# A change to a kernel

A Trainium2 kernel in raw Bass. Each change is traced through the code before it is run; then its result is given, and at the end why.

## The inputs

From the reference program:

~~~python
D_MODEL = 1024
BATCH = 1
SEQ = 256
DEPTH = 2
GRID_W = 64
CTX_LEN = 256
HEAD_DIM = 64
N_SLOTS = D_MODEL // HEAD_DIM
CONV_CH = D_MODEL // 2
CONV_W = 3
NA_HEADS = N_SLOTS // 2
NA_ROWS = 8
NA_COLS = 16
SWA_HEADS = N_SLOTS // 2
SWA_KV_HEADS = max(1, SWA_HEADS // 4)
SWA_WINDOW = 128
BLOCK = 128
DIFF_HEADS = N_SLOTS // 4
D_FF = 256 * math.ceil(8 * D_MODEL / 3 / 256)
N_EXPERTS = 8
TOP_K = 2
D_FF_EXPERT = D_FF // 2
ROPE_THETA = 10000.0
EPS = 1e-6
NEG = -1e30
N_EVEN = (DEPTH + 1) // 2
N_ODD = DEPTH // 2
NA_W = NA_HEADS * HEAD_DIM
EV_Q = 3 * CONV_CH + NA_W
EV_KV = 2 * NA_W
EV_OUT = CONV_CH + NA_W
C_Q = SWA_HEADS * HEAD_DIM
C_KV = SWA_KV_HEADS * HEAD_DIM
D_QK = DIFF_HEADS * 2 * HEAD_DIM
D_V = DIFF_HEADS * 2 * HEAD_DIM
OD_Q = C_Q + D_QK
OD_KV = 2 * C_KV + D_QK + D_V
OD_OUT = C_Q + D_V
DEPTH_2 = 1
A_HEAD_DIM = 64
A_HEADS_PER_GROUP = 4
A_GROUPS = ((128, 1), (512, 4), (2048, 16))
A_HEADS = A_HEADS_PER_GROUP * len(A_GROUPS)
B_HEADS = 8
B_NOPE = 64
def setup_inputs(seed=0):
    out = dict(first_inputs(seed))
    for name, value in second_inputs(seed + 1).items():
        if name != "x":
            out[name + "_2"] = value
    return out
def setup_inputs(seed=0):
    import zlib
    import numpy as np
    out = dict(_drawn_inputs(seed))
    spreads = {}
    factors = {'ev_q_g': 8.0,
     'ev_k_g': 8.0,
     'ev_rpb': 8.0,
     'od_cq_g': 8.0,
     'od_ck_g': 8.0,
     'od_sink': 8.0,
     'od_dq_g': 8.0,
     'od_dk_g': 5.448,
     'od_lam_q1': 3.032,
     'od_lam_k2': 5.406,
     'b_gate_2': 8.0,
     'mla_q_norm_2': 3.251,
     'od_subln_g': 3.112}
    for name, (base, spread) in spreads.items():
        noise = np.random.default_rng([zlib.crc32(name.encode()), seed]).standard_normal(out[name].shape)
        drawn = base * np.exp(spread * noise) if base else spread * noise
        out[name] = jnp.asarray(drawn.astype(out[name].dtype))
    for name, factor in factors.items():
        out[name] = (out[name] * factor).astype(out[name].dtype)
    return out
~~~

## The kernel

This version passes the check below. Parts that the changes do not touch are left out, as marked.

~~~python
import math
from contextlib import ExitStack
import numpy as np
import concourse.bass as bass
from concourse import mybir
F32 = mybir.dt.float32
R32 = mybir.dt.float32r
U32 = mybir.dt.uint32
I32 = mybir.dt.int32
ALU = mybir.AluOpType
ACT = mybir.ActivationFunctionType
AX = mybir.AxisListType
D = 1024
NEG = -1e30
EPS = 1e-6
LAM_INIT = 0.8 - 0.6 * math.exp(-0.3 * 1)
KT = D // 128
(IDN, SEL, ROPC, ROPS, RAC, RAS, RMC, RMS, COLM, IOT, REV, NCORE) = (
# ... lines 19 to 25 stand in the diff
    "ev_w_in": (1, 1024, 3072), "ev_conv_w": (1, 3, 512), "ev_q_g": (1, 64), "ev_k_g": (1, 64),
    "ev_rpb": (1, 8, 15, 31), "ev_w_out": (1, 1024, 1024), "ffn_w1": (1, 1024, 2816),
    "ffn_w3": (1, 1024, 2816), "ffn_w2": (1, 2816, 1024), "od_w_in": (1, 1024, 2304),
    "od_cq_g": (1, 64), "od_ck_g": (1, 64), "od_sink": (1, 8), "od_dq_g": (1, 64),
# ... lines 30 to 36 left out
    "norm_mlp_pre_2": (1024,), "w_ff1_2": (1024, 4096), "w_ff2_2": (4096, 1024),
    "norm_mlp_post_2": (1024,),
}
def constants():
# ... lines 41 to 48 stand in the diff
    ang = (pos[:, :, None] * inv).astype(f).reshape(256, 32)
    inva = (f(500000.0) ** (-(np.arange(8, dtype=f) * f(2.0) / f(16)))).astype(f)
    anga = (t.astype(f)[:, None] * inva).astype(f)
    invm = (f(10000.0) ** (-(np.arange(16, dtype=f) * f(2.0) / f(32)))).astype(f)
# ... lines 53 to 56 left out
            c[:, base_c + i * w:base_c + (i + 1) * w] = np.cos(a[i * 128:(i + 1) * 128])
            c[:, base_s + i * w:base_s + (i + 1) * w] = np.sin(a[i * 128:(i + 1) * 128])
    col = np.arange(64)
    c0 = np.clip(col - 8, 0, 48)
# ... lines 61 to 67 stand in the diff
    masks = [dist <= 128]
    for dil in (1, 4, 16):
        masks.append((dist % dil == 0) & (dist // dil <= 64))
    for n, m in enumerate(masks):
        m = np.where(m, 0.0, NEG).astype(f)
        for i in range(2):
            at = SWAM + n * 512 + i * 256
            c[:, at:at + 256] = m[i * 128:(i + 1) * 128]
# ... lines 76 to 79 left out
class Tok:
    def __init__(self, eng):
        self.eng, self.used, self.sem, self.val = eng, False, None, None
class Queue:
# ... lines 84 to 86 left out
    def __call__(self, fn, *waits, dma=None):
        t = Tok(self.name)
        self.cur.append((self.wanted(waits), fn, t, dma))
# ... lines 90 to 92 left out
    def wanted(self, waits):
        ws, todo = [], list(waits)
# ... lines 95 to 102 left out
    def mark(self):
        m = []
        self.cur.append(m)
        return m
# ... lines 107 to 119 left out
    def number(self, sem):
        n = 0
        for _, _, t, dma in walk(self.items):
            if t.used and dma is None:
                n += 1
                t.sem, t.val = sem, n
    def emit(self, eng, flag, items=None, seen=None):
        seen = {} if seen is None else seen
        for x in self.items if items is None else items:
# ... lines 129 to 131 left out
            if isinstance(x, Branch):
                steps = {}
                for _, _, t, dma in walk(x.items):
                    sm, v, by = (dma[0], dma[1], 16) if dma else (t.sem, t.val, 1)
# ... lines 136 to 138 left out
                for w in x.waits:
                    eng.wait_ge(w.sem, w.val)
# ... lines 141 to 149 left out
            ws, fn, t, dma = x
            for w in ws:
                if w.eng == self.name == "pe":
                    continue
                if seen.get(id(w.sem), 0) < w.val:
                    eng.wait_ge(w.sem, w.val)
                    seen[id(w.sem)] = w.val
            ins = fn(eng)
            if t.used and dma is None:
                ins.then_inc(t.sem, 1)
# ... lines 160 to 168 left out
class Slot:
    def __init__(self, ap, sem=None):
        self.ap, self.sem, self.n, self._free, self.held = ap, sem, 0, [], False
    @property
    def free(self):
        return self._free
    @free.setter
    def free(self, toks):
        self._free, self.held = toks, False
class Ring:
    def __init__(self, slots):
        self.slots, self.at = slots, 0
    def take(self, hold=True):
        s = self.slots[self.at % len(self.slots)]
        self.at += 1
        assert not (hold and s.held)
        s.held = hold
        return s
def build(nc, I, cst_d, scr_d, out_d, stage):
    ctx = ExitStack()
    with ctx:
        _build(nc, ctx, I, cst_d, scr_d, out_d, stage)
def _build(nc, ctx, I, cst_d, scr_d, out_d, stage):
    def sb(name, cols, dt=F32):
        return ctx.enter_context(nc.sbuf_tensor(name, [128, cols], dt))
    def sem(name):
        return ctx.enter_context(nc.semaphore(name))
    pe, act, dve, pool, sp = (Queue(n) for n in ("pe", "act", "dve", "pool", "sp"))
    engines = {"pe": pe, "act": act, "dve": dve, "pool": pool, "sp": sp}
    def dma(q, out, in_, s, count, *waits):
        q(lambda e: e.dma_start(out, in_).then_inc(s, 16), *waits, dma=(s, count))
        d = Tok("dma")
        d.sem, d.val = s, count
        return d
# ... lines 203 to 205 left out
    def finish(flag=None):
        while open_phases:
            open_phases[-1].close()
        return _finish(nc, ctx, engines, h_t, hready, out_d, s_out, dma, sem, flag)
    cst = sb("cst", NCORE)
# ... lines 211 to 230 stand in the diff
    s_vec = sem("s_vec")
    s_h = sem("s_h")
    s_scr = sem("s_scr")
    s_bias = sem("s_bias")
    s_out = sem("s_out")
    s_l1 = sem("s_l1")
    s_b2 = sem("s_b2")
    class Phase:
        count = 0
        def __init__(self):
# ... lines 241 to 243 left out
            self.name = f"ph{Phase.count}_"
            self.n = 0
        def __call__(self, cols, dt=F32, parts=128):
            self.n += 1
            return self.stack.enter_context(nc.sbuf_tensor(f"{self.name}{self.n}", [parts, cols], dt))[:, :]
        def pair(self, cols):
            return self(cols, R32), self(cols, R32)
        def slots(self, n, cols, dt=F32):
            return Ring([Slot(self(cols, dt)) for _ in range(n)])
# ... lines 253 to 287 stand in the diff
        d = dve(lambda e: e.tensor_tensor(lo, src, hi.bitcast(F32), ALU.subtract), a, *waits)
        return [a, d]
    def sub(x, *idx):
        return tuple(y[idx] for y in x)
# ... lines 292 to 296 left out
    def mm(out, lhsT, rhs, start, stop, *waits):
        return pe(lambda e: e.matmul(out, lhsT, rhs, start=start, stop=stop), *waits)
    def tr(out, in_, *waits):
        p = in_.shape[0]
        return pe(lambda e: e.transpose(out, in_, cst[0:p, IDN:IDN + p]), *waits)
    def tt(q, out, a, b, op, *waits):
        return q(lambda e: e.tensor_tensor(out, a, b, op), *waits)
# ... lines 304 to 309 left out
    def af(out, in_, func, *waits, bias=None, scale=None, accum=None):
# ... lines 311 to 318 left out
    def copy(q, out, in_, *waits):
        if q is act:
            return af(out, in_, ACT.Copy, *waits)
        return q(lambda e: e.tensor_copy(out, in_), *waits)
# ... lines 323 to 335 left out
    rows = {}
    at = 0
    vec_loads = []
    for name, src, n in (
        ("c", I["c"][0], 8), ("cc", I["c_ctx"], 8), ("n1a", I["norm1_g"][0], 8), ("n1b", I["norm1_g"][1], 8),
        ("n2a", I["norm2_g"][0], 8), ("n2b", I["norm2_g"][1], 8), ("mixpre", I["norm_mix_pre_2"], 8),
        ("mlppre", I["norm_mlp_pre_2"], 8), ("conv", I["ev_conv_w"][0].rearrange("a b -> (a b)"), 12),
        ("qn", I["mla_q_norm_2"], 4), ("kvn", I["mla_kv_norm_2"], 2), ("sub", I["od_subln_g"][0], 1),
    ):
        rows[name] = at
        vec_loads.append((vr1[at:at + n, :], src.rearrange("(a b) -> a b", b=128)))
        at += n
    for name in ("ev_q_g", "ev_k_g"):
        rows[name] = at
        for j in range(2):
            vec_loads.append((vr1[at:at + 1, 64 * j:64 * j + 64], I[name]))
        at += 1
    vec_loads.append((vr2[0:96, :], I["ada_b"].rearrange("l (a b) -> (l a) b", b=128)))
    load(act, cst[:, :], cst_d[:, 0:NCORE], s_small, c_small)
    for n, (o, i_) in enumerate(vec_loads):
        c_vec[0] += 16
        t_vec = dma(act, o, i_, s_vec, c_vec[0], z_vr)
    t_cst = load(act, SM[0:1, 0:1], cst_d[0:1, 0:1], s_small, c_small)
# ... lines 359 to 438 stand in the diff
        t = ts(dve, ss, ss, 1.0 / w, ALU.mult, EPS, ALU.add, *waits)
        return tt(pool, ss, ss, EXPO[:, 0:1].broadcast_to([128, n]) if n > 1 else EXPO[:, 0:1], ALU.pow, t, z_e)
    def norm_T(tiles, ready, xs, tmps, group, out, col0, *waits):
        toks = []
        for t in range(2):
            ss = SS[:, t:t + 1]
            x = xs.take()
            a = af(x.ap, tiles[t], ACT.Square, ready[t], *waits, x.free, ssf[t], accum=ss)
            r = rstd(ss, 1, D, a)
# ... lines 448 to 452 left out
        for k0 in range(0, KT, 2):
# ... lines 454 to 460 left out
            for k in range(k0, k0 + 2):
# ... lines 462 to 465 left out
                else:
                    fr.append(ts(dve, o_, i_, sc(k), ALU.mult, sh(k), ALU.add, p, gt, tm.free, *waits))
            b.free = [fr[-1]]
            e = parts(v3(tm.ap, 2), sub(out, slice(None), slice(k0, k0 + 2), slice(col0, col0 + 256)), fr, *waits)
# ... lines 470 to 479 left out
    def head_norm(src, nh, hd, dst, ready, ss, sq, *waits):
        w = nh * hd
        a = af(sq[:, 0:w], src, ACT.Square, ready, *waits)
# ... lines 483 to 485 left out
        t2 = tt(dve, dst.rearrange("p (h d) -> p h d", d=hd), src.rearrange("p (h d) -> p h d", d=hd),
                ss[:, 0:nh].rearrange("p (h o) -> p h o", o=1).broadcast_to([128, nh, hd]), ALU.mult, r, *waits)
        return t2
    def attention(units, P, PT, after, filler=()):
# ... lines 490 to 493 left out
        def scores(u):
            u["P"] = []
            for i, (qs, keys) in enumerate(u["qk"]):
                b = ring5.take()
                at = 0
# ... lines 499 to 505 left out
                at = 0
# ... lines 507 to 558 left out
    def residual(dst, ps, g, tmp, *waits):
        t = tt(dve, tmp, ps, g, ALU.mult, *waits)
        t2 = tt(pool, dst, dst, tmp, ALU.add, t, *waits)
        return t, t2
    def proj(x, nt, K, src, n, ready, banks, last=True):
        bs = [banks.take() for _ in range(nt)]
        kc = 2048 // n
        for k0 in range(0, K, kc):
            m = min(kc, K - k0)
            w, tw, s = wload(src[k0 * 128:(k0 + m) * 128, :], m, n)
# ... lines 569 to 577 left out
    def feat(x, src, f0, m, ntok, ready, banks):
        w, tw, s = wload(src[:, f0 * 128:(f0 + m) * 128], KT, m * 128)
        per = 512 // ntok
        res = []
        for j in range(m):
            if j % per == 0:
                b = banks.take()
            o = (j % per) * ntok
            for k in range(KT):
                p = mm3(b.ap[:, o:o + ntok], sub(w, slice(None), k, slice(j * 128, (j + 1) * 128)),
                        sub(x, slice(None), k, slice(0, ntok)), k == 0, k == KT - 1, tw, ready, b.free)
            if j % per == per - 1 or j == m - 1:
                res.append((b, p))
        s.free = [p]
        return res
    hready = [t_h] * 4
    def out_proj(w_src, yT, yready, nt, gate, gtok, tmps, tmpfree):
        ends = [None] * nt
        for half in range(2):
            for t, (b, p) in enumerate(proj(yT, nt, KT, w_src[:, half * 512:half * 512 + 512], 512, yready, ring6)):
                tm = tmps[(half * nt + t) % len(tmps)]
                g = gate[:, (t // 2) * D + half * 512:(t // 2) * D + half * 512 + 512]
                t1, t2 = residual(h_t[t][:, half * 512:half * 512 + 512], b.ap[:, :], g, tm.ap, p, gtok, tm.free,
                                  tmpfree, hready[t])
                b.free = [t1]
                tm.free = [t2]
# ... lines 604 to 615 stand in the diff
    L0 = Phase()
    QT, KTT, V = L0(2048), L0(2048), L0(2048)
    YC = v3(L0.pair(2048), 4)
    BREV = (L0(2048), L0(2048))
    LA = Phase()
    AT4 = v3(LA.pair(4096), KT)
    XS = LA.slots(2, 1024)
    TM = LA.slots(3, 512)
# ... lines 624 to 626 left out
    dep = [r_sh1["t"], r_sc1["t"]]
    g0 = mod_group("n1a", sh1, sc1, 0, dep)
    g1 = mod_group("n1a", sh1, sc1, 1, dep)
    a_ready = norm_T(h_t[0:2], hready[0:2], XS, TM, g0, AT4, 0, fz) + \
        norm_T(h_t[2:4], hready[2:4], XS, TM, g1, AT4, 256, fz)
    z_rp = pool(lambda e: e.memset(RP, 0.0), fz)
    t_rp = dma(pool, RP[0:120, 48:79], I["ev_rpb"][0].rearrange("h r c -> (h r) c"), s_scr, 16, z_rp)
    t_sc = dma(pool, scr_d[:, :], RP[0:120, :], s_scr, 32, t_rp)
    nb = 0
    for i in range(2):
        for rr in range(2):
            for h in range(8):
                src = bass.AP(tensor=scr_d.tensor, offset=(h * 15 + 7 - 2 * i - rr) * 128,
# ... lines 640 to 654 left out
    for which in range(3):
        res = proj(AT4, 4, KT, I["ev_w_in"][0, :, 1536 + which * 512:2048 + which * 512], 512, a_ready, ring8)
        for t, (b, p) in enumerate(res):
# ... lines 658 to 671 left out
            dst = (QT3, KT3)[which][:, :, t * 128:(t + 1) * 128]
            src = b2.ap[:, :].rearrange("p (c t) -> p c t", c=4)
# ... lines 674 to 681 left out
    for jj in range(2):
        ps = [feat(AT4, I["ev_w_in"][0, :, c0:c0 + 512], 2 * jj, 2, 512, a_ready, ring8) for c0 in (512, 1024, 0)]
        for j in (2 * jj, 2 * jj + 1):
# ... lines 685 to 693 left out
            e3 = ts(dve, cv3, CU3[:, :, 0:256], VT[:, rows["conv"] + j:rows["conv"] + j + 1], ALU.mult, None, None,
                    e2, t_vt, cvfree[j % 3])
            e4 = stt(cv3, CU3[:, :, 1:257], VT[:, rows["conv"] + 4 + j:rows["conv"] + 5 + j], cv3, ALU.mult, ALU.add, e3)
            e5 = stt(cv3, CU3[:, :, 2:258], VT[:, rows["conv"] + 8 + j:rows["conv"] + 9 + j], cv3, ALU.mult, ALU.add, e4)
# ... lines 698 to 700 left out
            e7 = parts(CV, sub(YC, slice(None), j), e6)
# ... lines 702 to 704 left out
    LA.close()
    LB = Phase()
    YNT = v3(LB.pair(2048), 4)
    P = [LB(512) for _ in range(4)]
# ... lines 709 to 717 stand in the diff
    y_ready = []
    def finish_tile(bank, den, tok, nh, hd, yslot, dstT, at, *waits):
        rd = dve(lambda e: e.reciprocal(den, den), tok, *waits)
        e = tt(dve, yslot.ap[:, 0:nh * hd].rearrange("p (h d) -> p h d", d=hd),
               bank.ap[:, 0:nh * hd].rearrange("p (h d) -> p h d", d=hd),
               den.rearrange("p (h o) -> p h o", o=1).broadcast_to([128, nh, hd]), ALU.mult, rd, yslot.free, *waits)
        bank.free = [e]
        return to_T(yslot, e, nh * hd // 128, dstT, at, *waits)
    def to_T(yslot, e, nchunk, dst, at, *waits):
        b = ring5.take()
        for c in range(nchunk):
            t = tr(b.ap[:, c * 128:(c + 1) * 128], yslot.ap[:, c * 128:(c + 1) * 128], e, b.free)
        yslot.free = [t]
        src = b.ap[:, 0:nchunk * 128].rearrange("p (c t) -> p c t", c=nchunk)
        r = parts(src, sub(dst, slice(None), slice(0, nchunk), slice(at, at + 128)), t, *waits)
        b.free = r
        return r
    for t in range(4):
        ob = oring.take(False)
        ofree = list(ob.free)
        for h in range(8):
# ... lines 739 to 752 left out
            units.append(dict(skew=True, qk=[(q, keys)], v=v, o=ob.ap[:, h * 64:(h + 1) * 64], neg=[NEGM[:, n_:n_ + 1]],
                              den=[DEN[:, n_:n_ + 1]], pre=[qk_done, t_bm], done=done,
                              ofree=(lambda ob=ob, h=h: ob.free if h == 0 else None)))
    attention(units, P, PTb, f1, fill)
    f2 = fence()
    out_proj(I["ev_w_out"][0], [sub(YC, slice(None), k) for k in range(4)] + [sub(YNT, slice(None), k) for k in range(4)],
             [conv_done, y_ready], 4, GBC, [r_g1["t"]], TMPS, f2)
# ... lines 760 to 768 stand in the diff
    L0.close()
    LF = Phase()
    AT4 = v3(LF.pair(4096), KT)
    LX = Phase()
    XS, TM = LX.slots(2, 1024), LX.slots(3, 512)
    gr = [mod_group("n2a", sh2, sc2, v, dep) for v in range(2)]
    a_ready = norm_T(h_t[0:2], hready[0:2], XS, TM, gr[0], AT4, 0, f3) + \
        norm_T(h_t[2:4], hready[2:4], XS, TM, gr[1], AT4, 256, f3)
    f4 = fence()
    LX.close()
    HID = v3(LF.pair(11 * 512), 11)
# ... lines 780 to 791 stand in the diff
                r1[j][0].free = [e1]
                e2 = tt(dve, th.ap, sl.ap, r3[j][0].ap[:, :], ALU.mult, e1, r3[j][1], th.free, f4)
                r3[j][0].free = [e2]
                sl.free = [e2]
                e3 = parts(th.ap, sub(HID, slice(None), f0_ + j), e2, hfree)
                th.free = e3
                hid_ready[f0_ + j] = e3
# ... lines 799 to 805 stand in the diff
                                  GBC[:, (t // 2) * D + half * 512:(t // 2) * D + half * 512 + 512],
                                  tm.ap, p, r_g2["t"], tm.free, hready[t], f4)
                b.free = [t1]
                tm.free = [t2]
# ... lines 810 to 837 stand in the diff
    MSK = A3(512)
    GAIN = A3(256)
    LV = A3(256)
    SNK = A3(8)
    c_l1 = [0]
    for i, nm in enumerate(("od_cq_g", "od_ck_g", "od_dq_g", "od_dk_g")):
        c_l1[0] += 16
        dma(act, GAIN[:, i * 64:(i + 1) * 64], I[nm].broadcast_to([128, 64]), s_l1, c_l1[0], f5)
    for i, nm in enumerate(("od_lam_q1", "od_lam_k1", "od_lam_q2", "od_lam_k2")):
        c_l1[0] += 16
        dma(act, LV[:, i * 64:(i + 1) * 64], I[nm].broadcast_to([128, 64]), s_l1, c_l1[0], f5)
# ... lines 849 to 851 left out
    dma(act, SUBG, I["od_subln_g"].broadcast_to([128, 128]), s_l1, c_l1[0] - 16, f5)
    dma(act, SNK, I["od_sink"].broadcast_to([128, 8]), s_l1, c_l1[0], f5)
    c_l1[0] += 16
    t_l1 = dma(act, MSK, cst_d[:, SWAM:SWAM + 512], s_l1, c_l1[0], f5)
# ... lines 856 to 882 left out
    AT4 = v3(A3.pair(4096), KT)
    LX = Phase()
    XS, TM = LX.slots(2, 1024), LX.slots(3, 512)
    dep = [r_sh1["t"], r_sc1["t"]]
    gr = [mod_group("n1b", sh1, sc1, v, dep) for v in range(2)]
    a_ready = norm_T(h_t[0:2], hready[0:2], XS, TM, gr[0], AT4, 0, f5) + \
# ... lines 889 to 894 left out
    XN = Ring([Slot(A3(512)) for _ in range(2)])
    XR = Ring([Slot(A3(512)) for _ in range(3)])
    XT = Ring([Slot(A3(512)) for _ in range(2)])
# ... lines 898 to 900 left out
    def rope(x, g, i, nh, dst, tmp, ready, *waits):
# ... lines 902 to 904 left out
        a = tt(dve, dst.rearrange("p (h f) -> p h f", h=nh), x.rearrange("p (h f) -> p h f", h=nh), tc, ALU.mult,
               ready, t_tab, *waits)
        for r_ in range(2):
            tsv = TS5[:, g, i, :, r_, :].rearrange("p (o q) f -> p o q f", o=1).broadcast_to([128, nh, 2, 16])
            b = tt(pool, t4[:, :, :, r_, :], x4[:, :, :, 1 - r_, :], tsv, ALU.mult, ready, t_tab, *waits)
        return tt(dve, dst, dst, tmp, ALU.add, a, b)
    def qkv_unit(b, at, w, g, t, p, dst3, dup):
# ... lines 912 to 914 left out
        ss.free = sq.free = [n_]
# ... lines 916 to 922 left out
        xn.free = [r]
# ... lines 924 to 930 left out
        src = xt if dup else xr
        for c in range(nc_):
            tp = tr(b2.ap[:, c * 128:(c + 1) * 128], src.ap[:, c * 128:(c + 1) * 128], r, b2.free)
        xr.free = [tp]
        xt.free = xt.free + [tp]
        e = copy(either(), dst3[:, 0:nc_, t * 128:(t + 1) * 128],
                 b2.ap[:, 0:nc_ * 128].rearrange("p (c t) -> p c t", c=nc_), tp, f6)
        b2.free = [e]
# ... lines 939 to 958 left out
    f7 = fence()
    P = [XN.slots[0].ap, XN.slots[1].ap, XR.slots[0].ap, XR.slots[1].ap]
    PTb = [XT.slots[0].ap, XT.slots[1].ap]
    yn_slots = [Slot(SQ.slots[0].ap), Slot(SQ.slots[1].ap)]
    units = []
# ... lines 964 to 987 left out
    for t in range(2):
        ob = oring.take(False)
        for h in range(4):
# ... lines 991 to 996 left out
            def done(tok, t=t, h=h, ob=ob):
                if h == 3:
                    ys = yn_slots[t % 2]
                    ss, sq = ssn.take(), dslots[0]
                    e = head_norm(ob.ap[:, :], 4, 128, ys.ap, tok, ss.ap, sq.ap, ys.free, ss.free, sq.free, f7)
# ... lines 1002 to 1004 left out
                           SUBG.rearrange("p (o f) -> p o f", o=1).broadcast_to([128, 4, 128]), ALU.mult, e, t_sub)
                    y_ready.append(to_T(ys, e, 4, sub(YT, slice(None), slice(4, 8)), t * 128))
            units.append(dict(qk=qk, v=v, o=ob.ap[:, h * 128:(h + 1) * 128],
                              neg=[NEGM[:, n_:n_ + 1], NEGM[:, n_ + 1:n_ + 2]],
# ... lines 1009 to 1015 stand in the diff
    if stage == 3:
        return finish()
    f9 = fence()
    A3.close()
    M = Phase()
    XSP = [M.pair(1024) for _ in range(2)]
    CM = M(NMOE)
    GATE, SELM, RANK = M(16), M(16), M(16)
    RW = M(64).rearrange("p (k e) -> p k e", k=KT)
    LG, MX, IX = M(16), M(16), M(16)
    IXu, FLG = M(16, U32), M(2, I32)
    MACC = [M(1024) for _ in range(2)]
    s_rw = sem("s_rw")
    dma(act, CM, cst_d[:, NCORE:NCORE + NMOE], s_rw, 16, f9)
    t_rw = dma(act, RW, I["moe_router"][0].rearrange("(k p) e -> p k e", p=128), s_rw, 32, f9)
    LX = Phase()
    XS = LX.slots(2, 1024)
    XT32 = LX(2048).rearrange("p (k t) -> p k t", k=KT)
# ... lines 1034 to 1043 left out
    a_ready = []
# ... lines 1045 to 1053 left out
        b.free = [e]
# ... lines 1055 to 1061 left out
    b.free = [e]
# ... lines 1063 to 1084 left out
    mm(b.ap[:, 0:8], up, SELM[:, 0:8], True, True, gate_t, b.free, t_rw)
    mm(b.ap[:, 8:16], up, SELM[:, 8:16], True, False)
    mm(b.ap[:, 8:16], on, SELM[:, 0:8], False, True)
    mm(b.ap[:, 16:24], on, SELM[:, 0:8], True, False)
    p = mm(b.ap[:, 16:24], on, SELM[:, 8:16], False, True)
    t_rank = copy(dve, RANK, b.ap[:, 0:16], p, f9)
    cntv = b.ap[:, 16:24]
    m = dve(lambda e_: e_.tensor_reduce(MX[:, 7:8], cntv, AX.X, ALU.max), p, gate_t)
    m2 = ts(dve, FLG[:, 0:1], MX[:, 7:8], float(CAP), ALU.is_gt, None, None, m)
    b.free = [t_rank, m]
    f10 = fence()
    LX.close()
    PM = [v3(M(1024, R32), 8) for _ in range(2)]
    XG = v3(M.pair(1024), KT)
    TMG = M.slots(2, 512)
    SIL, HD = M.slots(2, 512), M.slots(2, 512)
# ... lines 1101 to 1112 stand in the diff
    onehot = {}
    def make_onehot(base, free):
        for ex in range(8):
            for t in range(2):
                c = t * 8 + ex
                src = CM[:, IOTS:IOTS + 128]
# ... lines 1119 to 1124 left out
                onehot[ex, t] = ts(dve, PM[t][:, ex, :], src, rk, ALU.is_equal, SELM[:, c:c + 1], ALU.mult, t_rank, q,
                                   free, m2)
    SHR = M(16)
    def gather(ex):
        b = ring8.take()
# ... lines 1130 to 1133 left out
        b.free = [e]
# ... lines 1135 to 1156 left out
    def hidden(ex, f0_, fw, ready):
        b1, b3 = ring8.take(), ring8.take()
        for k0 in (0, 4):
            for nm, b in (("moe_w1", b1), ("moe_w3", b3)):
                w, tw, s_ = wload(I[nm][0, ex, k0 * 128:(k0 + 4) * 128, f0_:f0_ + fw], 4, fw)
# ... lines 1162 to 1169 left out
        b1.free = [e1]
        e2 = tt(dve, hd.ap[:, 0:fw], sl.ap[:, 0:fw], b3.ap[:, 0:fw], ALU.mult, e1, p, hd.free, f10)
        b3.free = [e2]
        sl.free = [e2]
# ... lines 1174 to 1179 left out
        hd.free = [p]
        r = parts(b.ap[:, 0:fw].rearrange("p (k n) -> p k n", k=n),
                  sub(HT, slice(None), slice(f0_ // 128, f0_ // 128 + n)), p, HTf)
        b.free = r
        return r
    def scatter(ex, pt, pte, yr):
        for t in range(2):
            for half in range(2):
# ... lines 1188 to 1191 left out
                dst = MACC[t][:, hs]
# ... lines 1193 to 1199 left out
        pt.free = [p]
        YPf[:] = [p]
    CH = ((0, 512), (512, 512), (1024, 384))
    def experts():
        nxt = gather(0)
        late = None
        for ex in range(8):
            pt, pte, ready = nxt
# ... lines 1208 to 1216 left out
            for k0 in range(0, 11, 2):
                m_ = min(2, 11 - k0)
                w, tw, s_ = wload(I["moe_w2"][0, ex, k0 * 128:(k0 + m_) * 128, :], m_, 1024)
# ... lines 1220 to 1231 left out
            for half in range(2):
                r = parts(yb[half].ap[:, :], sub(YP, slice(None), slice(half * 512, half * 512 + 512)), p, YPf)
# ... lines 1234 to 1237 left out
    make_onehot(0, f10)
    experts()
    del ahead[:]
    fb = fence()
    for q in (pe, act, dve, sp):
        q.branch(m2)
    make_onehot(CAP, fb)
    experts()
    for q in (pe, act, dve, sp):
        q.join()
    del ahead[:]
    fb = fence()
    for t in range(2):
# ... lines 1251 to 1258 stand in the diff
    S = Phase()
    PG = S(1024)
    BG = GBC
    dma(act, BG[0:1, :], I["b_gate_2"].rearrange("(o n) -> o n", o=1), s_b2, 16, f11)
    t_b2 = dma(act, PG, I["norm_mix_post_2"].rearrange("(o n) -> o n", o=1).broadcast_to([128, D]), s_b2, 32, f11)
    GA = [S(2048) for _ in range(2)]
    QA = v3(S(6 * 256), 6)
    KA = v3(S(6 * 256), 6)
    VA = v3(S(2 * 768), 2)
    QCT = v3(S.pair(4 * 256), 4)
    KCT = v3(S.pair(2 * 256), 2)
    KPE = S(64)
    XR = S.slots(3, 512)
    RT = S.slots(2, 384)
    SQ = S.slots(2, 512)
    SA = Phase()
    AT2 = v3(SA.pair(2048), KT)
    LX = Phase()
    XS, TM = LX.slots(2, 1024), LX.slots(3, 512)
    a_ready = norm_T(h_t[0:2], hready[0:2], XS, TM, ((lambda k: col("mixpre", k)), None, [t_vt]), AT2, 0, f11)
# ... lines 1279 to 1281 left out
    for n in range(6):
        res = proj(AT2, 2, KT, I["w_in_2"][:, n * 384:(n + 1) * 384], 384, a_ready, ring8)
        for t, (b, p) in enumerate(res):
# ... lines 1285 to 1309 left out
            dst = (QA if n < 2 else KA)[:, (n % 2) * 3:(n % 2) * 3 + 3, t * 128:(t + 1) * 128]
# ... lines 1311 to 1315 left out
    for c0, w_, wr, nm, dst in ((2304, 512, 512, "qn", QCT), (2816, 288, 256, "kvn", KCT)):
# ... lines 1317 to 1351 left out
        rt.free = [r]
# ... lines 1353 to 1366 left out
    SC = Phase()
    MSK = SC(1536)
    P = [SC(256) for _ in range(4)]
    PTb = [SC(256) for _ in range(2)]
    YA = [Slot(SC(256)) for _ in range(2)]
    QM, KM = v3(SC(2048), 8), v3(SC(2048), 8)
    s_m2 = sem("s_m2")
    t_msk = dma(act, MSK, cst_d[:, DILM:DILM + 1536], s_m2, 16, f13)
    units = []
# ... lines 1376 to 1378 left out
    for t in range(2):
        oa, obk = oring.take(False), oring.take(False)
        for h in range(12):
# ... lines 1382 to 1387 left out
            at = (g % 2) * 256 + hh * 64 if g < 2 else hh * 64
            n_ = t * 12 + h
            def done(tok, t=t, h=h, oa=oa, obk=obk):
# ... lines 1391 to 1409 left out
                t3 = v3(XR.slots[t].ap[:, 0:256], 4)
# ... lines 1411 to 1441 left out
        for half in range(2):
# ... lines 1443 to 1446 left out
        for half in range(2):
# ... lines 1448 to 1472 left out
        rt.free = rtb.free = [r]
        kpe = KPE[:, t * 32:(t + 1) * 32].rearrange("p (o f) -> p o f", o=1).broadcast_to([128, 8, 32])
        kr = copy(pool, k4[:, :, 64:96], kpe, t_kpe[t], f14, kfree)
        for x_, dst, dep_ in ((x4, QM, [r]), (k4, KM, [es, kr])):
# ... lines 1477 to 1487 left out
    units = []
# ... lines 1489 to 1511 left out
        for half in range(2):
# ... lines 1513 to 1547 left out
    for half in range(2):
# ... lines 1549 to 1559 left out
    T = Phase()
    PG2 = T(1024)
    s_pg = sem("s_pg")
    t_pg = dma(act, PG2, I["norm_mlp_post_2"].rearrange("(o n) -> o n", o=1).broadcast_to([128, D]), s_pg, 16, f18)
    AT2 = v3(T.pair(2048), KT)
    LX = Phase()
    XS, TM = LX.slots(2, 1024), LX.slots(3, 512)
    a_ready = norm_T(h_t[0:2], hready[0:2], XS, TM, ((lambda k: col("mlppre", k)), None, [t_vt]), AT2, 0, f18)
    f19 = fence()
# ... lines 1569 to 1574 stand in the diff
    for f0_ in range(0, 32, 2):
        for b, p in feat(AT2, I["w_ff1_2"], f0_, 2, 256, a_ready, ring4):
            r, q = RL.take(), RL.take()
            e = af(r.ap, b.ap[:, :], ACT.Relu, p, r.free, f19)
            b.free = [e]
            e2 = tt(dve, q.ap, r.ap, r.ap, ALU.mult, e, q.free, f19)
            r.free = [e2]
            e3 = parts(v3(q.ap, 2), sub(HID, slice(None), slice(f0_, f0_ + 2)), e2, f19)
            q.free = e3
            hid_ready += [e3, e3]
    yr = [[], []]
    for k0 in range(0, 32, 2):
        w, tw, s = wload(I["w_ff2_2"][k0 * 128:(k0 + 2) * 128, :], 2, 1024)
        for t in range(2):
            for half in range(2):
                bk = PS[4 + t * 2 + half]
# ... lines 1591 to 1597 left out
        s.free = [p]
    hready[0:2] = post_norm(YO, yr, PG2, t_pg, JK)
    return finish(FLG[0:1, 0:1])
def _finish(nc, ctx, engines, h_t, hready, out_d, s_out, dma, sem, flag):
    sp = engines["sp"]
    for t in range(2):
        last = dma(sp, out_d[0, t * 128:(t + 1) * 128, :], h_t[t], s_out, 16 * (t + 1), hready[t])
    sems = {n: sem(f"s_{n}") for n in engines}
# ... lines 1606 to 1609 left out
    def _(e):
# ... lines 1611 to 1613 left out
    def _(e):
        engines["pe"].emit(e, flag)
    @block.scalar
    def _(e):
        engines["act"].emit(e, flag)
    @block.vector
    def _(e):
        engines["dve"].emit(e, flag)
    @block.gpsimd
    def _(e):
        engines["pool"].emit(e, flag)
def kernel(**inputs):
# ... lines 1626 to 1633 left out
    cst = constants()
    arrays["in_constants"] = cst
    cst_d = nc.dram_tensor("in_constants", cst.shape, F32, kind="ExternalInput").ap()
    scr_d = nc.dram_tensor("bias_scratch", (120, 128), F32, kind="Internal").ap()
# ... lines 1638 to 1642 left out
~~~

## The check

Each version is built for the chip and then run in the instruction-level simulator with its race detector on. The run must end, and the outputs must be finite and agree with the reference within bounds. A version can fail by a data race, a semaphore race, a deadlock, NaN or inf, wrong values, a read of memory that it has not written, or a refusal by the build. The simulator fills memory that was never written with NaN and refuses most reads of bytes that still belong to an earlier tile.

## Change 1, to the kernel above

~~~diff
--- before.py
+++ after.py
@@ -19,7 +19,7 @@
     0, 128, 384, 448, 512, 528, 544, 576, 608, 672, 680, 808)
 IOTS, UPPER, ONES, NMOE = 0, 128, 256, 384
 SWAM, DILM, NCONST = NCORE + NMOE, NCORE + NMOE + 512, NCORE + NMOE + 2048
-CAP = 64
+CAP = 128
 SHAPES = {
     "x": (1, 256, 1024), "c": (1, 1024), "ctx": (1, 256, 1024), "c_ctx": (1024,),
     "ada_w": (2, 1024, 6144), "ada_b": (2, 6144), "norm1_g": (2, 1024), "norm2_g": (2, 1024),
@@ -41,8 +41,8 @@
     f = np.float32
     c = np.zeros((128, NCONST), f)
     c[:, IDN:IDN + 128] = np.eye(128, dtype=f)
-    c[0, SEL:SEL + 128] = 1.0
-    c[1, SEL + 128:SEL + 256] = 1.0
+    for v in range(2):
+        c[[v, v + 2, 4], SEL + v * 128:SEL + (v + 1) * 128] = 1.0
     t = np.arange(256)
     pos = np.stack([t // 64, t % 64], -1).astype(f)
     inv = (f(10000.0) ** (-np.arange(16, dtype=f) / f(16))).astype(f)
@@ -61,7 +61,6 @@
     ok = (col[None, :] >= c0[:, None]) & (col[None, :] < c0[:, None] + 16)
     c[:, COLM:COLM + 64] = np.tile(np.where(ok, 0.0, NEG).astype(f)[::-1], (2, 1))
     c[:, NCORE + IOTS:NCORE + IOTS + 128] = np.arange(128)
-    c[:, NCORE + IOTS + 64:NCORE + IOTS + 128] = -5000.0
     c[:, NCORE + UPPER:NCORE + UPPER + 128] = np.triu(np.ones((128, 128), f), 1)
     c[:, NCORE + ONES:NCORE + ONES + 128] = 1.0
     dist = np.abs(t[:, None] - t[None, :])
@@ -211,20 +210,21 @@
     ident = cst[:, IDN:IDN + 128]
     H = sb("H", 4 * D)
     h_t = [H[:, t * D:(t + 1) * D] for t in range(4)]
-    raws = [Slot(sb(f"raw{i}", 2048), sem(f"s_raw{i}")) for i in range(3)]
-    pairs = [Slot((sb(f"whi{i}", 2048, R32), sb(f"wlo{i}", 2048, R32))) for i in range(2)]
-    rawring, pairring = Ring(raws), Ring(pairs)
+    rawring = Ring([Slot(sb(f"raw{i}", 2048), sem(f"s_raw{i}")) for i in range(2)])
+    more_raws = [Slot(None, sem(f"s_more{i}")) for i in range(3)]
+    pairring = Ring([Slot((sb(f"whi{i}", 2048, R32), sb(f"wlo{i}", 2048, R32))) for i in range(3)])
     VT = sb("VT", 256)
-    MODT = sb("MODT", 160)
+    MODT = sb("MODT", 128)
+    STQ = sb("STQ", 32, R32)[:, :].rearrange("p (k v) -> p k v", v=4)
     GBC = sb("GBC", 2048)
     SM = sb("SM", 320)
     EXPO = sb("EXPO", 2)
-    ARb = ctx.enter_context(nc.sbuf_tensor("ARb", [2, D], F32))
-    GROW = ctx.enter_context(nc.sbuf_tensor("GROW", [2, 512], F32))
+    growring = Ring([Slot(ctx.enter_context(nc.sbuf_tensor(f"GROW{i}", [5, 512], F32)), sem(f"s_grow{i}")) for i in range(2)])
     PS = [Slot(ctx.enter_context(nc.psum_tensor(f"ps{i}", [128, 512], F32))) for i in range(8)]
     ring6 = Ring(PS[0:6])
     ring4 = Ring(PS[0:4])
     ring5 = Ring(PS[0:5])
+    ring7 = Ring(PS[0:5] + PS[6:8])
     ring8 = Ring(PS)
     oring = Ring(PS[6:8])
     s_small = sem("s_small")
@@ -253,35 +253,39 @@
         def close(self):
             open_phases.remove(self)
             self.stack.close()
+    def more_slots(phase, n, m, free):
+        for x in more_raws[:n]:
+            x.ap = phase(2048)
+            x.free = list(free)
+            rawring.slots.append(x)
+        for _ in range(m):
+            x = Slot(phase.pair(2048))
+            x.free = list(free)
+            pairring.slots.append(x)
+    def fewer_slots():
+        del rawring.slots[2:]
+        del pairring.slots[3:]
+        del ahead[3 - 1:]
     def v3(x, k):
         if isinstance(x, tuple):
             return tuple(v3(y, k) for y in x)
         return x.rearrange("p (k n) -> p k n", k=k)
     ahead = []
-    def wraw(src, k, n, alone=True):
-        if alone:
-            del ahead[:]
-        s = rawring.take()
-        v = s.ap[:, 0:k * n].rearrange("p (k n) -> p k n", k=k)
-        s.n += 16
-        t = dma(sp, v, src.rearrange("(k p) n -> p k n", p=128), s.sem, s.n, s.free)
-        return v, t, s
     def wload(src, k, n):
-        v, t, s = wraw(src, k, n, False)
-        p = pairring.take()
+        s, p = rawring.take(), pairring.take()
         hi, lo = (x[:, 0:k * n] for x in p.ap)
         raw = s.ap[:, 0:k * n]
+        s.n += 16
+        t = dma(sp, v3(raw, k), src.rearrange("(k p) n -> p k n", p=128), s.sem, s.n, s.free)
         free = list(p.free)
-        if len(ahead) >= len(pairring.slots) - 1:
-            ma, md = ahead.pop(0)
-        else:
-            ma, md = act.mark(), dve.mark()
+        spare = len(pairring.slots) - 1
+        ma, md = ahead.pop(0) if len(ahead) >= spare else (act.mark(), dve.mark())
         a = act.into(ma, lambda e: e.activation(hi, raw, ACT.Copy), t, free)
         d = dve.into(md, lambda e: e.tensor_tensor(lo, raw, hi.bitcast(F32), ALU.subtract), t, a, free)
         s.free = [a, d]
-        while len(ahead) < len(pairring.slots) - 1:
+        while len(ahead) < spare:
             ahead.append((act.mark(), dve.mark()))
-        return tuple(x.rearrange("p (k n) -> p k n", k=k) for x in (hi, lo)), [a, d], p
+        return (v3(hi, k), v3(lo, k)), [a, d], p
     def parts(src, dst, *waits):
         hi, lo = dst
         a = act(lambda e: e.activation(hi, src, ACT.Copy), *waits)
@@ -359,80 +363,61 @@
     xs_d = [I["x"][0, 0:128, :], I["x"][0, 128:256, :], I["ctx"][0, 0:128, :], I["ctx"][0, 128:256, :]]
     for t in range(4):
         t_h = load(act, h_t[t], xs_d[t], s_h, c_h)
-    s_arb = sem("s_arb")
-    c_arb = [0]
-    arb_free = []
     z_e = dve(lambda e: e.memset(EXPO[:, :], -0.5))
     b0 = ring6.take()
     tr(b0.ap[:, 0:128], vr1, t_vec, t_cst, z_vr)
     t = tr(b0.ap[:, 128:256], vr2)
     t_vt = copy(dve, VT[:, :], b0.ap[:, 0:256], t)
     b0.free = [t_vt]
-    ST = SM[:, 8:24].rearrange("p (k v) -> p k v", v=2)
     sg = af(SM[:, 24:40], VT[:, 0:16], ACT.Silu, t_vt)
-    t_st = copy(dve, ST, SM[:, 24:40].rearrange("p (v k) -> p k v", v=2), sg)
+    t_st = parts(SM[:, 24:40].rearrange("p (v k) -> p k v", v=2), (STQ[:, :, 0:2], STQ[:, :, 2:4]), sg)
     def col(name, k=0):
         return VT[:, rows[name] + k:rows[name] + k + 1]
-    def mod_cols(l, part, dst, nv):
-        bank = {}
-        out = {}
-        def step(qq):
-            w, tw, s = wraw(I["ada_w"][l, :, part * D + qq * 256:part * D + qq * 256 + 256], KT, 256)
-            if qq == 0:
-                bank["b"] = modring.take()
-            b = bank["b"]
-            for j in range(2):
-                o = b.ap[:, (qq * 2 + j) * 2:(qq * 2 + j) * 2 + nv]
-                for k in range(KT):
-                    t = mm(o, w[:, k, j * 128:(j + 1) * 128], ST[:, k, 0:nv], k == 0, k == KT - 1, tw, t_st,
-                           b.free)
-            s.free = [t]
-            if qq == 3:
-                src = b.ap[:, 0:16].rearrange("p (k v) -> p k v", v=2)[:, :, 0:nv]
-                d = dst.rearrange("p (k v) -> p k v", v=2)[:, :, 0:nv]
-                bias = VT[:, 128 + l * 48 + part * 8:128 + l * 48 + part * 8 + 8]
-                for v in range(nv):
-                    t2 = tt(dve, d[:, :, v], src[:, :, v], bias, ALU.add, t, t_vt)
-                b.free = [t2]
-                out["t"] = t2
-        return [lambda: step(0), lambda: step(1), lambda: step(2), lambda: step(3)], out
-    def mod_rows(l, g, nv, dst, free):
+    modring = Ring(PS[5:6])
+    def modulation(l, part, dst, banks, nv=2, rows=False, free=None):
         out, st = {}, {}
-        at_b = (2 + 3 * g) * D
-        def step(half, kh):
-            at_ = (2 + 3 * g) * D + half * 512
-            if half == 0 and kh == 0:
-                for i in range(nv):
-                    c_arb[0] += 16
-                    st["arb"] = dma(pool, ARb[i:i + 1, :], I["ada_b"][l:l + 1, at_b:at_b + D], s_arb, c_arb[0],
-                                    list(arb_free))
-            w, tw, s = wraw(I["ada_w"][l, kh * 512:kh * 512 + 512, at_:at_ + 512], 4, 512)
+        def product(half, kh):
+            at = part * D + half * 512
+            w, tw, s = wload(I["ada_w"][l, kh * 512:kh * 512 + 512, at:at + 512], 4, 512)
             if kh == 0:
                 st["b"] = modring.take()
+                g = st["g"] = growring.take()
+                g.n += 16
+                st["bias"] = dma(pool, g.ap[4:5, :], I["ada_b"][l:l + 1, at:at + 512], g.sem, g.n, list(g.free))
             b = st["b"]
             for k in range(4):
-                t = mm(b.ap[0:nv, :], ST[:, kh * 4 + k, 0:nv], w[:, k, :], kh + k == 0, kh + k == 4, tw, t_st,
-                       b.free)
+                for i in range(2):
+                    t = mm(b.ap[0:4, :], STQ[:, kh * 4 + k, :], w[i][:, k, :], kh + k + i == 0,
+                           kh + k + i == 5, tw, t_st, b.free)
             s.free = [t]
-            if kh == 0:
-                return
-            grow = GROW[0:nv, :]
-            t = tt(dve, grow, b.ap[0:nv, :], ARb[0:nv, half * 512:half * 512 + 512], ALU.add,
-                   t, st["arb"], list(gfree))
-            b.free = [t]
-            arb_free[:] = [t]
-            gnew = []
-            for v in range(nv):
-                b = modring.take()
-                t2 = mm(b.ap[:, :], cst[0:nv, SEL + v * 128:SEL + v * 128 + 128], grow, True, True, t, b.free, t_cst)
-                gnew.append(t2)
-                t3 = copy(act, dst[:, v * D + half * 512:v * D + half * 512 + 512], b.ap[:, :], t2, free)
-                b.free = [t3]
-                out["t"] = t3
-            gfree[:] = gnew
-        return [lambda: step(0, 0), lambda: step(0, 1), lambda: step(1, 0), lambda: step(1, 1)], out
-    gfree = []
-    modring = Ring(PS[5:6])
+            if kh == 1:
+                g = st["g"]
+                r = copy(dve, g.ap[0:4, :], b.ap[0:4, :], t, list(g.free))
+                b.free = [r]
+                st[half] = (g, [r, st["bias"]])
+        def spread(half):
+            g, ready = st[half]
+            if rows:
+                for v in range(nv):
+                    b = banks.take()
+                    t = mm(b.ap[:, :], cst[0:5, SEL + v * 128:SEL + v * 128 + 128], g.ap[:, :], True, True, ready,
+                           b.free, t_cst)
+                    o = dst[:, v * D + half * 512:v * D + half * 512 + 512]
+                    out["t"] = copy(act, o, b.ap[:, :], t, free)
+                    b.free = [out["t"]]
+            else:
+                sel = cst[0:5, SEL:SEL + 256].rearrange("p (v c) -> p v c", v=2)[:, :, 0]
+                b = banks.take()
+                for j in range(4):
+                    t = mm(b.ap[:, j * 2:j * 2 + 2], g.ap[:, j * 128:(j + 1) * 128], sel, True, True, ready, b.free,
+                           t_cst)
+                out["t"] = copy(dve, dst[:, half * 8:half * 8 + 8], b.ap[:, 0:8], t, free)
+                b.free = [out["t"]]
+            g.free = [t]
+        def third():
+            product(1, 0)
+            spread(0)
+        return [lambda: product(0, 0), lambda: product(0, 1), third, lambda: product(1, 1), lambda: spread(1)], out
     SS = SM[:, 40:72]
     nss = [0]
     def rstd(ss, n, w, *waits):
@@ -604,12 +589,10 @@
                 ends[t] = t2
         for t in range(nt):
             hready[t] = ends[t]
-    sh1, sc1, sh2, sc2 = (MODT[:, i * 16:(i + 1) * 16] for i in range(4))
-    st, r_sh1 = mod_cols(0, 0, sh1, 2)
-    for f in st:
-        f()
-    st, r_sc1 = mod_cols(0, 1, sc1, 2)
-    for f in st:
+    sh1, sc1, sh2, sc2, sh1b, sc1b, sh2b, sc2b = (MODT[:, i * 16:(i + 1) * 16] for i in range(8))
+    st, r_sh1 = modulation(0, 0, sh1, ring5)
+    st2, r_sc1 = modulation(0, 1, sc1, ring5)
+    for f in st + st2:
         f()
     fz = fence()
     P0.close()
@@ -709,9 +692,9 @@
     PTb = [LB(512) for _ in range(2)]
     yn_slots = [Slot(LB(512)) for _ in range(2)]
     TMPS = [Slot(LB(512)) for _ in range(4)]
-    st_g1, r_g1 = mod_rows(0, 0, 2, GBC, None)
-    st_a, r_sh2 = mod_cols(0, 3, sh2, 2)
-    st_b, r_sc2 = mod_cols(0, 4, sc2, 2)
+    st_g1, r_g1 = modulation(0, 2, GBC, ring5, rows=True)
+    st_a, r_sh2 = modulation(0, 3, sh2, ring5)
+    st_b, r_sc2 = modulation(0, 4, sc2, ring5)
     fill = st_g1 + st_a + st_b
     NEGM, DEN = SM[:, 144:176], SM[:, 176:208]
     units = []
@@ -760,9 +743,6 @@
     f3 = fence()
     if stage == 1:
         return finish()
-    st, r_g2 = mod_rows(0, 1, 2, GBC, f3)
-    for f in st:
-        f()
     dep = [r_sh2["t"], r_sc2["t"]]
     f3 = fence()
     LB.close()
@@ -780,12 +760,24 @@
     SIL, THD = LF.slots(3, 512), LF.slots(3, 512)
     TMPS = [Slot(LF(512)) for _ in range(4)]
     hfree = f4
+    more_slots(LF, 1, 0, f4)
+    fill, r_g2 = modulation(0, 5, GBC, ring7, rows=True, free=f3)
+    st, r_sh1 = modulation(1, 0, sh1b, ring7)
+    st2, r_sc1 = modulation(1, 1, sc1b, ring7)
+    st3, r_sh2 = modulation(1, 3, sh2b, ring7)
+    st4, r_sc2 = modulation(1, 4, sc2b, ring7)
+    fill += st + st2 + st3 + st4
+    def step():
+        if fill:
+            fill.pop(0)()
     for blk in range(2):
         hid_ready = [None] * 11
         for f0_ in range(0, 11, 2):
             m = min(2, 11 - f0_)
-            r1 = feat(AT4, I["ffn_w1"][0, :, blk * 1408:(blk + 1) * 1408], f0_, m, 512, a_ready, ring8)
-            r3 = feat(AT4, I["ffn_w3"][0, :, blk * 1408:(blk + 1) * 1408], f0_, m, 512, a_ready, ring8)
+            r1 = feat(AT4, I["ffn_w1"][0, :, blk * 1408:(blk + 1) * 1408], f0_, m, 512, a_ready, ring7)
+            step()
+            r3 = feat(AT4, I["ffn_w3"][0, :, blk * 1408:(blk + 1) * 1408], f0_, m, 512, a_ready, ring7)
+            step()
             for j in range(m):
                 sl, th = SIL.take(), THD.take()
                 e1 = af(sl.ap, r1[j][0].ap[:, :], ACT.Silu, r1[j][1], sl.free, f4)
@@ -799,7 +791,7 @@
         ends = [None] * 4
         for half in range(2):
             res = proj([sub(HID, slice(None), k) for k in range(11)], 4, 11,
-                       I["ffn_w2"][0, blk * 1408:(blk + 1) * 1408, half * 512:half * 512 + 512], 512, hid_ready, ring8)
+                       I["ffn_w2"][0, blk * 1408:(blk + 1) * 1408, half * 512:half * 512 + 512], 512, hid_ready, ring7)
             for t, (b, p) in enumerate(res):
                 tm = TMPS[t]
                 t1, t2 = residual(h_t[t][:, half * 512:half * 512 + 512], b.ap[:, :],
@@ -810,28 +802,17 @@
                 ends[t] = t2
         hfree = [p]
         hready[:] = ends
+    while fill:
+        step()
+    fewer_slots()
     if stage == 2:
         return finish()
     f5 = fence()
-    for i, (part, dst, nv) in enumerate(((0, sh1, 2), (1, sc1, 2), (3, sh2, 1), (4, sc2, 1))):
-        st, r = mod_cols(1, part, dst, nv)
-        for f in st:
-            f()
-        if i == 0:
-            r_sh1 = r
-        elif i == 1:
-            r_sc1 = r
-        elif i == 2:
-            r_sh2 = r
-        else:
-            r_sc2 = r
     G1BC, G2BC = GBC[:, 0:D], GBC[:, D:2 * D]
-    st, r_g1 = mod_rows(1, 0, 1, G1BC, f5)
-    for f in st:
-        f()
-    st, r_g2 = mod_rows(1, 1, 1, G2BC, f5)
-    for f in st:
-        f()
+    st, r_g1 = modulation(1, 2, G1BC, ring5, nv=1, rows=True, free=f5)
+    st2, r_g2 = modulation(1, 5, G2BC, ring5, nv=1, rows=True, free=f5)
+    fill = st + st2
+    sh1, sc1, sh2, sc2 = sh1b, sc1b, sh2b, sc2b
     f5 = fence()
     LF.close()
     A3 = Phase()
@@ -1009,7 +990,7 @@
                               den=[DEN[:, n_:n_ + 1], DEN[:, n_ + 1:n_ + 2]], dd=DEN[:, n_:n_ + 2],
                               rd=RD[:, n_:n_ + 2], lam=LM[:, 4:5], diff=True, pre=[qk_done, t_lam, t_sub], done=done,
                               ofree=(lambda ob=ob, h=h: ob.free if h == 0 else None)))
-    attention(units, P, PTb, f7)
+    attention(units, P, PTb, f7, fill)
     f8 = fence()
     TMPS = [Slot(CQT[:, i * 512:(i + 1) * 512]) for i in range(2)] + [Slot(DQT[:, i * 512:(i + 1) * 512]) for i in range(2)]
     out_proj(I["od_w_out"][0], YT, y_ready, 2, G1BC, [r_g1["t"]], TMPS, f8)
@@ -1101,12 +1082,7 @@
     HT = v3(M.pair(1408), 11)
     PT = [Slot(M(256, R32)) for _ in range(2)]
     YP = M.pair(1024)
-    xraws = [Slot(M(2048), sem(f"s_xraw{i}")) for i in range(1)]
-    xpairs = [Slot(M.pair(2048)) for i in range(1)]
-    for x in xraws + xpairs:
-        x.free = list(f10)
-    rawring.slots += xraws
-    pairring.slots += xpairs
+    more_slots(M, 3, 0, f10)
     XGf, HTf, YPf = [f10], [f10], [f10]
     ptr = Ring(PT)
     macc = [[None, None], [None, None]]
@@ -1251,8 +1227,7 @@
         a = tt(dve, MACC[t], MACC[t], G2BC, ALU.mult, macc[t], r_g2["t"])
         hready[t] = tt(dve, h_t[t], h_t[t], MACC[t], ALU.add, a, hready[t])
     f11 = fence()
-    del rawring.slots[3:]
-    del pairring.slots[2:]
+    fewer_slots()
     M.close()
     if stage == 4:
         return finish(FLG[0:1, 0:1])
@@ -1569,6 +1544,7 @@
     LX.close()
     HID = v3(T.pair(32 * 256), 32)
     RL = T.slots(2, 512)
+    more_slots(T, 1, 0, f19)
     YO = [T(1024) for _ in range(2)]
     JK = T(1024)
     hid_ready = []
~~~

### Trace

1. The diff in order.
- `CAP` goes from 64 to 128. `SEL` becomes five rows. The -5000 fill of `IOTS` columns 64 to 127 goes away.
- Raw slots go from 3 to 2, with three spare `more_raws`. Pairs go from 2 to 3. `STQ` and two `GROW` tensors [5,512] arrive; `ARb` goes. `ring7` leaves out PS[5].
- `more_slots` and `fewer_slots` are added. `wraw`, with its `del ahead[:]`, is removed, and `wload` keeps `spare = len(pairring.slots) - 1`.
- `modulation` replaces `mod_cols` and `mod_rows`, through `wload`, modring (PS[5]), growring and a spread bank.
- Layer 0 and 1 modulations become fillers, with FFN on `ring7`. Layer 1 gains `sh1b` and its siblings, and the odd attention gets `fill`.
- MoE takes `more_slots(M, 3, 0, f10)`; T takes `more_slots(T, 1, 0, f19)`.

2. Arithmetic of `modulation`. `STQ[:, k, :]` holds hi v0, hi v1, lo v0, lo v1. The start test `kh + k + i == 0` holds only at (0,0,0), and `== 5` only at (1,3,1). PSUM rows 0 to 3 are copied into `g.ap[0:4]` and the bias lands in row 4. `c[[v, v + 2, 4], ...] = 1.0` sums rows v, v+2 and 4, which is the right value. The column form writes `half*8 + j*2 + v`, the old (k v) layout. Both parts of `STQ` are written before use, since the matmul waits `t_st`.

3. Ordering of grow rows. Do the DMA and the next copy race the spread matmul? Both wait `list(g.free)`, which is the last spread matmul, and the spread waits `[r, st["bias"]]`. The Trainium skill's PSUM page says matmuls start and complete in program order, so the last token covers the earlier ones. Each slot has its own semaphore with one DMA in flight, so +16 counts cannot mix. Closed.

4. Held slots. Modring is taken at kh 0 and freed at kh 1. Growring: `third` takes slot 1, then `spread(0)` frees slot 0, and `spread(1)` frees slot 1. In FFN, r1 takes 2 banks, a spread at most 2, r3 2; two adjacent steps are never both spreads, so at most 6 of 7 are in use. PS[5] is outside `ring7`, `ring5` and `oring`, so the open accumulation is alone in its bank.

5. MoE constants. `IOTS` is now 0..127, matching `CAP` 128 with `base` 0 or 128, and 256 tokens cannot pass 256. The full 128 columns are wanted now.

6. Space. Persistent bytes: cst 3232, H 16384, raws 16384, pairs 49152, VT 1024, MODT 512, STQ 128, GBC 8192, SM 1280, EXPO 8, GROW 4096; total 100392. LF: 32768 + 45056 + 12288 + 8192 + 8192 = 106496, sum 206888. T: 4096 + 16384 + 65536 + 4096 + 8192 + 8192 + 4096 = 110592, sum 210984. The usable space is about 208 KiB, so T fits by about 1,800 bytes on the printed allocations. M is about 101440, sum about 201832. LA and A3 have unprinted tensors and cannot be totalled.

7. Conversion placement. With three pairs, spare is 2. The first `wload` places its conversion in place and leaves two marks. After that, conversion n sits on act and dve at the position of `wload` n-2. Its pair slot waits the matmuls of n-3, which are queued before that position. That closes for the permanent slots.

8. Question: may a newly added raw slot be used through a mark older than its fence? `x.free = list(free)` makes the slot's DMA wait the fence, and the conversion waits that DMA (`t`). If the conversion's mark lies before the fence's act or dve token, then the conversion waits the DMA, the DMA waits the fence, and the fence token stands behind the conversion on the same queue. The first two loads after a growth use such old marks, because `more_slots(..., 0, ...)` leaves spare at 2 and `ahead` already holds 2. The removed code raised spare from 1 to 2 at M, so its first load there took current marks.

9. Growth in LF. Loads so far: P0 8, QKV 3×2 = 6, conv 6, fillers 12, out_proj 4, sum 36. The ring is now 3 long: load 36 uses slot 0, load 37 slot 1, load 38 slot 2. Load 38 uses the mark left at load 36, after f4. No cycle here.

10. Growth in M. LF adds 5×4 = 20 for fillers and 2×(12 + 6) = 36 for FFN: 92. The odd projection is partly unprinted; widths 512, 512, 256, 512, 512 of the 2304 columns give 2+2+1+2+2 = 9: 101. `fill` adds 8: 109. out_proj adds 4: 113. The ring becomes 5 long, so load 113 takes slot 3 and load 114 slot 4, both new and both waiting f10. The mark for 113 was laid at load 111, inside the odd `out_proj`. Between it and f10 stand instructions such as the DVE rank copy `t_rank` and the `FLG` compare. If f10 carries the dve position, the dve conversion of load 113 precedes it and can never start.

11. How firm is the count? Only a total divisible by 5 avoids a new slot for the two old marks. Splitting the 256 columns as 128 + 128 gives 114, slot 4, also bad. As a cross-check on the earlier code: its raw count at M is also 113, ring length 4, slot 1, with current marks; the next load, on the old mark, takes raw slot 2 and pair 66 mod 3 = 0, both old. It therefore ran by the luck of its count, consistent with this mechanism.

12. Could `ahead` be emptied in between? The printed M setup has no such line, and `fewer_slots()` after FFN keeps two marks (`del ahead[3 - 1:]`). The bodies of `fence` and the router are left out. The explicit `del ahead[:]` right before `fb = fence()` would be idle if `fence` emptied it, so a hidden clearing is unlikely but not excluded.

13. Growth in T has the same form and is safe only if the count there is divisible by 3. Loads in the B attention are unprinted, so that count stays open.

14. Weighing. Values, banks, grow rows and the printed space sums hold. The one cycle found is in M: a conversion queued before f10 waits a DMA that waits f10. It does not depend on timing; it rests on the inferred 9 loads and on no hidden clearing. The forecast is a deadlock at the first expert weight loads.

Verdict before the run: it deadlocks (chance of passing: 32 in 100).

### Result

The version deadlocked.

~~~text
DeadlockException: Deadlock detected!
simulate(): machine quiescent with 39 timeline(s) still parked — deadlock:
  core 0 I-14087: parked on SemWait { wait: SyncWait { sync_type: semaphore, id: 103, ant_name: Some("s_more1"), wait_mode: sem_ge_imm, wait_value: Some(16), wait_reg: None }, receive_overhead_ns: 8 }
  core 0 I-17537: parked on SemWait { wait: SyncWait { sync_type: semaphore, id: 119, ant_name: Some("s_act"), wait_mode: sem_ge_imm, wait_value: Some(351), wait_reg: None }, receive_overhead_ns: 11 }
  core 0 I-20750: parked on SemWait { wait: SyncWait { sync_type: semaphore, id: 120, ant_name: Some("s_dve"), wait_mode: sem_ge_imm, wait_value: Some(716), wait_reg: None }, receive_overhead_ns: 35 }
  core 0 I-387: parked on SemWait { wait: SyncWait { sync_type: semaphore, id: 121, ant_name: Some("s_pool"), wait_mode: sem_ge_imm, wait_value: Some(74), wait_reg: None }, receive_overhead_ns: 0 }
  core 0 I-5861: parked on SemWait { wait: SyncWait { sync_type: semaphore, id: 120, ant_name: Some("s_dve"), wait_mode: sem_ge_imm, wait_value: Some(720), wait_reg: None }, receive_overhead_ns: 29 }
[cut]
~~~

## Trying a fix

Steps 8 and 10 hold: `s_more1` at 16 is the first load into ring slot 3, added by `more_slots(M, 3, 0, f10)`, and its conversion sits in a mark older than `f10`. Marks must be laid anew at each growth; the shared helper covers LF, M and T.

~~~diff
--- before.py
+++ after.py
@@ -255,4 +255,5 @@
             self.stack.close()
     def more_slots(phase, n, m, free):
+        del ahead[:]
         for x in more_raws[:n]:
             x.ap = phase(2048)
~~~

With `ahead` empty, the first load after a growth lays its conversion at the current place, and later loads use marks no older than that one, so every conversion stands behind the fence that its DMA awaits. Pair waits reach only matmuls already queued, and no byte is added. The discarded marks are empty lists. The remaining risk is a fault in the expert or T code that the deadlock hid, such as a race or a wrong value; it is modest. Chance of passing: 82 in 100.

The patched version passed the check.

The run confirms that laying new marks at each growth removes the deadlock, and that nothing behind it fails; the patched version was not run on a chip. It cures the fault and gives up only early placement for the first conversions after each growth. "Marks must be laid anew at each growth" is too strong for LF: step 9 shows that the first two loads there take old slots. T's need was not tested alone.

## Why change 1 failed

The rule comes from the code: a conversion must not stand ahead of the fence its slot waits for. The body of `fence` is left out, so that `f10` waits for the act and dve positions is inferred; the wait on `s_more1` and the passing patch, which moves only the positions of conversions, bear it out. Before the change, raising `spare` at M gave only the first load a current mark; the next used an old mark and was spared because its count chose old slots. A chip would hang too, since the waits are emitted in the same per-engine order and, by the Trainium skill's TensorE page, ScalarE and VectorE queues are strict FIFO.

The trace in hindsight. Step 8 found the mechanism and step 10 placed it in M. The recount agrees: 92 loads through LF, 109 before `out_proj`, 113 before M, and 113 mod 5 = 3 is `more_raws[1]`.

Step 1's "Layer 0 and 1 modulations become fillers" is too broad: parts 0 and 1 of layer 0 still run at once, its parts 2, 3 and 4 were fillers before, and only its part 5 becomes one.

Step 6 has a slip, "M is about 101440": the printed M allocations give 101640 bytes, sum 202032, still under the usable space of about 208 KiB.

Step 10's 9 odd-layer loads rested on partly unprinted code, and step 12 left open whether something clears `ahead`. The result supports the count and shows that no such clearing saved M: step 11's alternative of 114 would have parked `s_more2` first. Step 13's doubt about T stays open for the failing version, which stopped in M; the patched version clears the marks there as well.

To carry over. When a change adds buffers that wait a fence to a ring whose work is placed at positions reserved earlier, check whether reservations made before that fence survive, and count which slot the first loads after the growth take.
